# A change to a kernel

A Trainium2 kernel in Tile. Each change is traced through the code before it is run; then its result is given, and at the end why.

## The inputs

From the reference program:

~~~python
D_MODEL = 1024
BATCH = 1
SEQ = 256
DEPTH = 1
N_HEADS = 8
QK_NOPE_DIM = 64
QK_ROPE_DIM = 32
V_HEAD_DIM = 64
Q_LORA_RANK = 256
KV_LORA_RANK = 256
ROPE_THETA = 10000.0
ATTN_WIDTH = N_HEADS * V_HEAD_DIM
Q_BLOCK = 128
FOURIER_GROUPS = 8
FOURIER_GROUP_DIM = 64
FOURIER_WIDTH = FOURIER_GROUPS * FOURIER_GROUP_DIM
N_BRANCHES = 2
N_EXPERT_GROUPS = 4
EXPERTS_PER_GROUP = 8
N_EXPERTS = N_EXPERT_GROUPS * EXPERTS_PER_GROUP
TOP_K_INNER = 2
D_EXPERT = 256
N_ADA = 6
EPS = 1e-6
IN_SIZES = (Q_LORA_RANK, KV_LORA_RANK, QK_ROPE_DIM, FOURIER_WIDTH, N_BRANCHES * D_MODEL)
IN_SPLITS = tuple(int(v) for v in np.cumsum(IN_SIZES)[:-1])
IN_COLS = int(sum(IN_SIZES))
DEPTH_2 = 2
GRID_W = 64
CTX_LEN = 256
HEAD_DIM = 64
NA_HEADS = D_MODEL // 2 // HEAD_DIM
NA_WIN_ROWS = 8
NA_WIN_COLS = 16
DIFF_HEAD_DIM = 64
DIFF_V_DIM = 2 * DIFF_HEAD_DIM
DIFF_HEADS = D_MODEL // 2 // DIFF_V_DIM
NA_WIDTH = NA_HEADS * HEAD_DIM
DIFF_QK_WIDTH = DIFF_HEADS * 2 * DIFF_HEAD_DIM
N_MOD = 9
def setup_inputs(seed=0):
    out = dict(first_inputs(seed))
    for name, value in second_inputs(seed + 1).items():
        if name != "x":
            out[name + "_2"] = value
    return out
def setup_inputs(seed=0):
    import zlib
    import numpy as np
    out = dict(_drawn_inputs(seed))
    spreads = {}
    factors = {'g_norm_mix': 8.0,
     'g_q_lat': 8.0,
     'g_kv_lat': 8.0,
     'b_gates': 8.0,
     'g_norm_ffn': 2.821,
     'b_router_group': 6.133,
     'b_router_expert': 8.0,
     'na_rpb_2': 6.134}
    for name, (base, spread) in spreads.items():
        noise = np.random.default_rng([zlib.crc32(name.encode()), seed]).standard_normal(out[name].shape)
        drawn = base * np.exp(spread * noise) if base else spread * noise
        out[name] = __import__('jax').numpy.asarray(drawn.astype(out[name].dtype))
    for name, factor in factors.items():
        out[name] = (out[name] * factor).astype(out[name].dtype)
    return out
~~~

## The kernel

This version passes the check below. Parts that the changes do not touch are left out, as marked.

~~~python
import math
from contextlib import ExitStack, contextmanager, nullcontext
import numpy as np
import concourse.bass as bass
import concourse.tile as tile
from concourse import mybir
F32 = mybir.dt.float32
F32R = mybir.dt.float32r
I32 = mybir.dt.int32
ALU = mybir.AluOpType
AF = mybir.ActivationFunctionType
AX = mybir.AxisListType
# ... lines 13 to 20 left out
def shape_constants():
# ... lines 22 to 35 left out
    slot = 128.0 * np.arange(16)[None, :] + np.arange(128)[:, None]
# ... lines 37 to 48 left out
    c["K_iota"] = np.broadcast_to(np.arange(256), (128, 256)).astype(f).copy()
# ... lines 50 to 56 left out
SMALL = (("b_sh1", "b_sc1"), ("g_mix",), ("g_q",), ("g_kv",), [f"g2_{i}{j}" for i in range(2) for j in range(3)], ("subln",),
         [f"conv{j}" for j in range(3)])
# ... lines 59 to 63 left out
class Pool:
    def __init__(self, p, bufs):
        self.p, self.bufs = p, bufs
    def tile(self, shape, dt, tag=None, name=None, bufs=1):
        tag = tag or name
        return self.p.tile(list(shape), dt, tag=tag, name=name or tag, bufs=self.bufs.get(tag, bufs))
class Turns:
    def __init__(self, *pools):
        self.n = {}
        self.use(*pools)
    def use(self, *pools):
        self.pools = [(p[0], p[2:]) for p in pools for _ in range(p[1])]
    def tile(self, shape, dt, tag):
# ... lines 77 to 83 stand in the diff
    def __getitem__(self, idx):
        a, c = idx
        j = c.start // 256
        return self.parts[j][a, slice(c.start - 256 * j, c.stop - 256 * j)]
class Background:
    def __init__(self):
        self.q, self.done, self.frac, self.hold = [], set(), 0.0, 0
        self.ctx = nullcontext
    def add(self, name, gen):
        self.q.append((name, gen))
    def step(self, n=1.0):
        if self.hold:
            self.hold -= 1
            return
        self.frac += n
        while self.frac >= 1 and self.q:
# ... lines 100 to 102 left out
    def one(self):
        name, gen = self.q[0]
        try:
            with self.ctx():
                next(gen)
        except StopIteration:
            self.q.pop(0)
            self.done.add(name)
    def need(self, *names):
        while not all(n in self.done for n in names):
            self.one()
def body(tc, A, out, dbg=None, stop=None):
    nc = tc.nc
    V, S, P, PE = nc.vector, nc.scalar, nc.gpsimd, nc.tensor
# ... lines 117 to 121 left out
    def pool(stack, name, bufs=None, **k):
        return Pool(stack.enter_context(tc.tile_pool(name=name, bufs=1, **k)), bufs or {})
    cst = pool(es, "cst")
    xp = pool(es, "xp", dict(x=2))
    rawp = pool(es, "raw", dict(raw=RAW))
    bcp = pool(es, "bc", dict(bc=2))
    sm = pool(es, "sm", {})
    xhp = pool(es, "xh", dict(xh=2))
    psp = pool(es, "ps", dict(mm=4, fl=2, tr=2), space=bass.MemoryType.PSUM)
    drp = pool(es, "dr", {}, space=bass.MemoryType.DRAM)
    accp = pool(es, "acc", dict(acc=2))
    e0 = es.enter_context(ExitStack())
    c0p = pool(e0, "c0")
    nmm = [0, 6]
    def pmm(shape=(128, 512), dt=F32):
        nmm[0] = (nmm[0] + 1) % nmm[1]
        return psp.tile(shape, dt, tag="mm" if nmm[0] < 4 else "fl")
    def pfl(shape=(128, 512), dt=F32):
        return psp.tile(shape, dt, tag="fl")
    def ptr(shape=(128, 512), dt=F32):
        return psp.tile(shape, dt, tag="tr")
    def half(h):
        return slice(512 * h, 512 * h + 512)
    def tok(t):
        return slice(128 * t, 128 * t + 128)
# ... lines 147 to 149 left out
    for i in range(3):
        S.activation(cact[:, i, :], cc[:, i, :], AF.Silu)
    cs1 = c0p.tile([128, 8, 32], F32, name="cs1")
    cs2 = c0p.tile([128, 8, 32], F32, name="cs2")
    for t_, cols in ((cs1, [0]), (cs2, [1, 2])):
        V.memset(t_, 0.0)
        for i, ci in enumerate(cols):
# ... lines 157 to 176 left out
    where = {}
# ... lines 178 to 182 left out
    colv = cst.tile([128, ncol], F32, name="colv")
    def gcol(name):
        c0, n = where[name]
        return colv[:, c0:c0 + n]
    bg, fl = Background(), Background()
    rows = {}
    def gemv_pe(w2d, c0, st):
        ps = pmm()
        wv = w2d.rearrange("(p j) n -> p j n", j=8)
        for j in range(8):
            raw = rawp.tile([128, 1024], F32, tag="raw")
# ... lines 194 to 205 left out
        for pg in gemv_pe(w2d, c0, cs1 if n == 1 else cs2):
# ... lines 207 to 217 left out
    def gemv(w2d, c0, b1d, cidx, early):
        accs = []
        for _ in cidx:
            acc = accp.tile([128, 1024], F32, tag="acc")
# ... lines 222 to 225 left out
        for j in range(8):
            raw = (rawp if early else mrawp).tile([128, 1024], F32, tag="raw")
# ... lines 228 to 231 left out
    def section(name, w2d, c0, b1d, cidx, early=False):
        for accs in gemv(w2d, c0, b1d, cidx, early):
            yield
        for i, acc in enumerate(accs):
# ... lines 236 to 238 left out
            for h in range(2):
                hi = sm.tile([128, 512], F32R, tag="rhi")
                lo = sm.tile([128, 512], F32R, tag="rlo")
                S.copy(hi, acc[:, half(h)])
                V.tensor_tensor(lo, acc[:, half(h)], hi.bitcast(F32), op=ALU.subtract)
                ps = ptr((1, 512))
                PE.matmul(ps, one_r, hi, start=True, stop=False)
                PE.matmul(ps, one_r, lo, start=False, stop=True)
                S.copy(rs[:, half(h)], ps)
            P.dma_start(row, rs)
    def want(name, *a, pe=False, **k):
        bg.add(name, (section_pe if pe else section)(name, *a, **k))
# ... lines 251 to 254 left out
    def ab(nsh, nsc, i, g, tag):
        st = sm.tile([16, 128], F32, name="abst", bufs=2)
        nc.sync.dma_start(st[0:8], rows[nsh, i].rearrange("o (k p) -> (o k) p", p=128))
        nc.sync.dma_start(st[8:16], rows[nsc, i].rearrange("o (k p) -> (o k) p", p=128))
        ps = ptr((128, 16))
        PE.transpose(ps, st, ident[:16, :16])
        r = sm.tile([128, 2, 8], F32, name=tag, bufs=2)
        V.scalar_tensor_tensor(r[:, 0, :], ps[:, 8:16], 1.0, g, op0=ALU.add, op1=ALU.mult)
        V.tensor_copy(r[:, 1, :], ps[:, 0:8])
        return r
    def rsqrt(v, n):
        z = sm.tile([128, n], F32, name=f"rs_z{n}", bufs=3)
        w = sm.tile([128, n], F32, name=f"rs_w{n}", bufs=3)
        vs = [v]
        for i in range(2):
            q = sm.tile([128, n], F32, name=f"rs_q{i}{n}", bufs=3)
            vs.append(q)
        V.tensor_scalar(z.bitcast(I32), v.bitcast(I32), 1, None, op0=ALU.arith_shift_right)
        V.tensor_scalar(z.bitcast(I32), z.bitcast(I32), -1, 0x5f3759df, op0=ALU.mult, op1=ALU.add)
        for i in range(2):
            V.tensor_scalar(vs[i + 1], v, 0.25 ** (i + 1), None, op0=ALU.mult)
        for q in vs:
# ... lines 277 to 283 left out
    def rms(xt, perm=False):
        xh = xhp.tile([128, 1024], F32, tag="xh")
        r = rms_r(xt, xh)
        if perm:
            V.tensor_scalar(xh.rearrange("t (j p) -> t j p", j=8), xt.rearrange("t (p j) -> t j p", j=8), r, -0.125, op0=ALU.mult, op1=ALU.mult)
        else:
            for h in range(2):
                V.tensor_scalar(xh[:, half(h)], xt[:, half(h)], r, -0.125, op0=ALU.mult, op1=ALU.mult)
        return xh
    def rms_r(xt, tmp):
        ss = sm.tile([128, 2], F32, name="ss", bufs=3)
        for h in range(2):
            S.activation(tmp[:, half(h)], xt[:, half(h)], AF.Square, scale=1.0 / 32, accum_out=ss[:, h:h + 1])
# ... lines 297 to 299 left out
    def tr4(src, k0, nk=4, alloc=ptr):
        ps = alloc((128, nk, 128))
        for k in range(nk):
            PE.transpose(ps[:, k, :], src[:, 128 * (k0 + k):128 * (k0 + k) + 128], ident)
        return ps
    def affine(i, dst, src, a, b):
        if i % 2:
            return V.tensor_scalar(dst, src, a, b, op0=ALU.mult, op1=ALU.add)
        return S.activation(dst, src, AF.Identity, scale=a, bias=b)
    def split(src, hi, lo):
        S.copy(hi, src)
        return V.tensor_tensor(lo, src, hi.bitcast(F32), op=ALU.subtract)
    def xpair(w, ntok, tag="xT"):
# ... lines 313 to 328 stand in the diff
        return w2d[128 * k0:128 * (k0 + nk), c0:c0 + n].rearrange("(k p) n -> p k n", p=128)
    def wtile(w, w2d, k0, nk, c0, n, rawp=rawp):
        ws = w2d if isinstance(w2d, tuple) else (w2d,)
        step = 1024 // (n * len(ws)) or 1
        res = []
        for k in range(0, nk, step):
            m = min(step, nk - k)
            raw = rawp.tile([128, m, n * len(ws)], F32, tag="raw")
            for j, src in enumerate(ws):
                nc.sync.dma_start(raw[:, :, n * j:n * j + n], wrows(src, k0 + k, m, c0, n))
            hi = w.tile([128, m, n * len(ws)], F32R, tag="whi")
            lo = w.tile([128, m, n * len(ws)], F32R, tag="wlo")
            split(raw, hi, lo)
            res += [(hi[:, i], lo[:, i]) for i in range(m)]
        return res
    def mm3(ps, xh, xl, wh, wl, start, stop):
        PE.matmul(ps, xh, wh, start=start, stop=False)
        PE.matmul(ps, xh, wl, start=False, stop=False)
        PE.matmul(ps, xl, wh, start=False, stop=stop)
    @contextmanager
    def after(*ops):
        with ExitStack() as st_:
            for op in ops:
                st_.enter_context(tc.issue_after(op.ins))
            yield
    def tick(rate):
        bg.step(rate)
        fl.step(FLD)
    def proj(w, xT, w2d, c0, n, groups, rate=0.0, pre=None, blocks=None, ws=None):
        blocks = blocks or list(range(0, len(xT), 4))
        last = blocks[-1] + 3
        res = {}
        ws = ws or {}
        for g, tts in enumerate(groups):
            for t in tts:
                res[t] = pmm((128, n))
            for kb in blocks:
                if g == 0:
                    tick(rate)
                    if kb not in ws:
                        ws[kb] = wtile(w, w2d, kb, 4, c0, n)
                for i in range(4):
                    for t in tts:
                        xh, xl = xT[kb + i]
                        mm3(res[t], xh[:, tok(t)], xl[:, tok(t)], *ws[kb][i], kb + i == blocks[0], kb + i == last and pre is None)
# ... lines 374 to 379 stand in the diff
        if s is None:
            V.tensor_tensor(tm, ps, gate[:, cs_], op=ALU.mult)
        else:
            V.scalar_tensor_tensor(tm, ps, s, gate[:, cs_], op0=ALU.mult, op1=ALU.mult)
        V.tensor_tensor(xt[:, cs_], xt[:, cs_], tm, op=ALU.add)
    w_ada, b_ada, w_fin, b_fin = A["w_ada"][0], A["b_ada"][0], A["w_ada_final"], A["b_ada_final"]
    mw, mb = A["mod_w_2"], A["mod_b_2"]
    x = [xp.tile([128, 1024], F32, tag="x") for _ in range(2)]
    ab1 = cst.tile([128, 2, 8], F32, name="ab1")
    bm = sm.tile([128, 8], F32, name="bm")
    for s_ in (1, 0):
        for ps in gemv_pe(w_ada, 1024 * s_, cs1):
            pass
        cp = sm.tile([128, 512], F32, tag=("rlo", "rhi")[s_])
        S.copy(cp, ps)
        if s_:
# ... lines 396 to 401 left out
            ps = ptr((128, ncol))
            PE.transpose(ps, stag, ident[:ncol, :ncol])
            V.tensor_copy(colv, ps)
            tri_r = c0p.tile([128, 128], F32R, tag="stag")
            V.tensor_copy(tri_r, tri)
            V.scalar_tensor_tensor(bm, gcol("b_sc1"), 1.0, gcol("g_mix"), op0=ALU.add, op1=ALU.mult)
        pk = ptr((128, 4, 2))
        for k in range(4):
            PE.matmul(pk[:, k, :], cp[:, tok(k)], sel[:, :, 0], start=True, stop=True)
        ps = pk.rearrange("p k h -> p h k")
        dst = ab1[:, 1 - s_, :].rearrange("p (h k) -> p h k", h=2)
        if s_:
            V.tensor_tensor(dst, ps, gcol("g_mix").rearrange("p (h k) -> p h k", h=2), op=ALU.mult)
            V.tensor_tensor(ab1[:, 0, :], ab1[:, 0, :], bm, op=ALU.add)
        else:
            V.tensor_tensor(dst, ps, gcol("b_sh1").rearrange("p (h k) -> p h k", h=2), op=ALU.add)
    srcs = {"a": (w_ada, b_ada, [0]), "f": (w_fin, b_fin, [0]), "m": (mw[0], mb[0], [1, 2])}
    for n, src, s_, on_pe in FIRST:
        w_, b_, ci = srcs[src]
        want(n, w_, 1024 * s_, b_, ci, **{"pe" if on_pe else "early": True})
    for i in range(2):
        for s_ in range(0 if i else 3, 9):
            want(f"m{i}_{s_}", mw[i], 1024 * s_, mb[i], [1, 2] if i == 0 and s_ < 5 else [1])
    e1 = es.enter_context(ExitStack())
    w = pool(e1, "w1", dict(whi=4, wlo=4, xTh=2, xTl=2, zn=2, qk=2, pr=2, pT=3, acc=1))
    w_in = A["w_in"][0]
    ws = {kb: wtile(w, w_in, kb, 4, 0, 512) for kb in (0, 4)}
    uT = norm_T(w, x, ab1, pmm)
# ... lines 430 to 434 left out
    split(brow, bh, bl)
# ... lines 436 to 446 left out
    parts = []
    rest = 2 * math.pi
    for _ in range(3):
        e = math.floor(math.log2(rest)) - 7
        q = math.floor(rest / 2.0 ** e) * 2.0 ** e
        parts.append(q)
        rest -= q
    parts.append(float(np.float32(rest)))
    MAGIC = 12582912.0
    for i, shift in enumerate([math.pi / 2, 0.0]):
# ... lines 457 to 459 left out
        V.tensor_scalar(kk, kk, MAGIC, None, op0=ALU.add)
# ... lines 461 to 476 left out
        V.tensor_tensor(ta, x1, cb, op=ALU.mult)
        V.tensor_tensor(tb, x2, sb, op=ALU.mult)
        V.tensor_tensor(td, x2, cb, op=ALU.mult)
        V.tensor_tensor(te, x1, sb, op=ALU.mult)
        V.tensor_tensor(dst[:, :, :, 0:16], ta, tb, op=ALU.subtract)
        V.tensor_tensor(dst[:, :, :, 16:32], td, te, op=ALU.add)
    bg.hold = 2
# ... lines 484 to 497 left out
    V.tensor_scalar(ss, ss, EPS, None, op0=ALU.add)
# ... lines 499 to 503 left out
    znT = accp.tile([128, 4, 256], F32, tag="acc")
    c0 = where["g_q"][0]
    for t in range(2):
        ps = tr4(zn[t], 0)
# ... lines 508 to 526 left out
        ps = pmm()
# ... lines 528 to 530 left out
        ps = pmm()
# ... lines 532 to 537 left out
    fin = [xhp.tile([128, 512], F32, tag="xh") for _ in range(2)]
    for t in range(2):
        S.copy(fin[t], psf[t])
    cs = accp.tile([128, 2, 512], F32, tag="acc")
# ... lines 542 to 544 left out
        ps = pmm()
# ... lines 546 to 556 left out
    def gate_chunk(g):
# ... lines 558 to 560 left out
        pss = proj(w, uT, w_in, 1056 + 512 * g, 512, [[0, 1]], R1, pre)
# ... lines 562 to 565 left out
    for hp in range(4):
        pTs = []
        for h in (2 * hp, 2 * hp + 1):
# ... lines 569 to 578 left out
            bg.step(BGH)
# ... lines 580 to 584 left out
            for t in range(2):
                ex = S.activation(pr[:, t, :], ps[:, t, :], AF.Exp, scale=scale, bias=nm[:, t:t + 1], accum_out=sums[:, t:t + 1])
# ... lines 587 to 589 left out
            pp = ptr((128, 2, 256))
# ... lines 591 to 594 left out
            if h % 2:
                S.copy(pT, pp)
# ... lines 597 to 599 left out
        po = pmm((128, 256))
# ... lines 601 to 605 left out
        split(po, *pair)
# ... lines 607 to 609 left out
    for h in range(2):
        for t in range(2):
            gh = gates[t].rearrange("p (b n) -> p b n", b=2)[:, :, half(h)]
            with tc.issue_after(ex.ins):
                S.activation(gh, gh, AF.Sigmoid)
# ... lines 615 to 621 left out
    bg.need("sh2", "sc2")
# ... lines 623 to 628 left out
    V.scalar_tensor_tensor(A2, A2, 1.0, g2, op0=ALU.add, op1=ALU.mult)
    mrg = [w.tile([128, 1024], F32, tag="qk"[t] + "f") for t in range(2)]
    mT = xpair(w, 256)
    for h in range(2):
        pa = proj(w, aT, A["w_branch_attn"][0], 512 * h, 512, [[0, 1]], R1)
        pf = proj(w, fT, A["w_branch_fourier"][0], 512 * h, 512, [[0, 1]], R1)
        for t in range(2):
            tm = w.tile([128, 512], F32, tag="pr")
            V.tensor_tensor(mrg[t][:, half(h)], pa[t], gates[t][:, 512 * h:512 * h + 512], op=ALU.mult)
            V.tensor_tensor(tm, pf[t], gates[t][:, 1024 + 512 * h:1536 + 512 * h], op=ALU.mult)
            V.tensor_tensor(mrg[t][:, half(h)], mrg[t][:, half(h)], tm, op=ALU.add)
            ps = tr4(mrg[t], 4 * h)
            split(ps, mT[h][0][:, :, tok(t)], mT[h][1][:, :, tok(t)])
    bg.need("gt1")
    gt1 = bcrow("gt1")
    mT = percol(mT)
    for h in range(2):
        po = proj(w, mT, A["w_out"][0], 512 * h, 512, [[0], [1]] if h else [[0, 1]], R1)
        for t in range(2):
            resid(w, x[t], half(h), po[t], gt1)
    bg.need("m0_0", "m0_1")
    mdc = ab("m0_0", "m0_1", 1, gcol("g2_00"), "md1")
    e1.close()
    if stop == "h1":
        dbg2("h", x)
        return es.close()
    ff = pool(es, "ff", dict(whi=FFB, wlo=FFB, xTh=2, xTl=2), side="right")
    xcp = pool(es, "xc", dict(xc=2), side="right")
# ... lines 657 to 663 stand in the diff
    xq = [(w.tile([128, 1024], F32R, name=f"xqh{t}"), w.tile([128, 1024], F32R, name=f"xql{t}")) for t in range(2)]
    slotid = w.tile([128, 16], F32, name="slotid")
    nc.sync.dma_start(slotid, A["K_misc"][:, 512 + NROW + 4:])
    xhs, affs = [], []
    for t in range(2):
        xh = rms(x[t], perm=True)
        for b in range(2):
            ps = tr4(xh, 4 * b)
# ... lines 672 to 674 left out
        xhs.append(xh)
    for t in range(2):
        nc.sync.dma_start(xc[t], A["ctx_2"][0, tok(t), :])
    def st(shape, name):
        return w.tile(shape, F32, name=name)
# ... lines 680 to 690 left out
        V.tensor_reduce(mx, v, axis=AX.X, op=ALU.max)
        V.tensor_tensor(oh, v, bro(mx, n), op=ALU.is_equal)
        V.tensor_tensor(oh, oh, rowc(desc, n), op=ALU.mult)
        mi = st([128, 2], name + "i")
        V.tensor_reduce(mi, oh, axis=AX.X, op=ALU.max)
        V.tensor_tensor(oh, oh, bro(mi, n), op=ALU.is_equal)
# ... lines 697 to 712 left out
    ps = ptr((128, 3, 32))
# ... lines 714 to 722 left out
    V.tensor_tensor(dsl, dsl, ovf, op=ALU.add)
# ... lines 724 to 730 left out
    with after(*affs):
        for t in range(2):
            split(xhs[t], *xq[t])
    def router_rest():
        dia = w.tile([128, 4, 128], F32, tag="csg")
        V.tensor_tensor(dia, ident.rearrange("p (o n) -> p o n", o=1).to_broadcast([128, 4, 128]),
                        dd.rearrange("p (a o) -> p a o", o=1).to_broadcast([128, 4, 128]), op=ALU.mult)
        pd = pmm()
        PE.matmul(pd, ones, dia.rearrange("p a n -> p (a n)"), start=True, stop=True)
        S.copy(drow, pd.rearrange("p (i n) -> p i n", i=2))
# ... lines 741 to 743 left out
        V.tensor_tensor(e2_, m2, m1, op=ALU.subtract)
# ... lines 745 to 747 left out
        V.tensor_reduce(den, gex, axis=AX.X, op=ALU.add)
# ... lines 749 to 773 left out
        V.tensor_scalar(tmp, a0, s1, None, op0=ALU.is_equal)
        return V.scalar_tensor_tensor(dst, a1, s2, tmp, op0=ALU.is_equal, op1=ALU.add)
    def load_gu(e_gate, e_up, b):
        raw = ering.tile([128, 2, 2, 256], F32, tag="raw")
# ... lines 778 to 780 left out
    def load_dn(e_down, s_):
        raw = ering.tile([128, 1024], F32, tag="raw")
        nc.sync.dma_start(raw, e_down.rearrange("(p s) n -> p s n", s=2)[:, s_])
        return raw
    def hidden(pg, wcol, pre="", bufs=2):
        sg = w.tile([128, 256], F32, tag=pre + "sg", bufs=bufs)
        S.activation(sg, pg[:, 0:256], AF.Silu)
        hh = w.tile([128, 2, 128], F32, tag=pre + "hh", bufs=bufs)
# ... lines 789 to 791 left out
    def hidden_T(hh, pre="", bufs=2):
        ps = ptr((128, 2, 128))
        for s_ in range(2):
            PE.transpose(ps[:, s_, :], hh[:, s_, :], ident)
        hT = w.tile([128, 2, 128], F32, tag=pre + "hT", bufs=bufs)
        V.tensor_copy(hT, ps)
        return hT
    def gather(g):
        for t in range(2):
            tmp = w.tile([128, 256], F32, tag="oh2")
            Sg = w.tile([128, 256], F32R, tag="Sg")
            last = onehot(Sg, tmp, iota, iota, ddg[:, t, g:g + 1], ddg[:, 2 + t, g:g + 1])
# ... lines 804 to 817 left out
        ps = ptr((128, 2, 2))
# ... lines 819 to 827 left out
    def overflow():
        most = nc.values_load(cnt_i[0:1, 0:1], min_val=0, max_val=T)
        with tc.If(most > CAP):
# ... lines 831 to 841 left out
            with tc.For_i(0, NE, 1) as e:
# ... lines 843 to 850 left out
                gu = [s_[ed].rearrange("o (p j) n -> p (o j) n", j=8) for s_ in (wg_, wu_)]
                dn_ = wd_[ed].rearrange("o (p s) n -> p (o s) n", s=2)
                for t in range(2):
                    pg = ptr()
                    for k in range(8):
# ... lines 856 to 860 left out
                        PE.matmul(pg.rearrange("p (g n) -> p g n", g=2), ot, ow, start=k == 0, stop=k == 7)
                    hT = hidden_T(hidden(pg, we[:, t:t + 1], "o_", 1), "o_", 1)
                    for h in range(2):
                        py = ptr()
                        for f in range(2):
                            ow = w.tile([128, 512], F32, tag="o_w", bufs=2)
                            nc.sync.dma_start(ow, dn_[:, f, half(h)])
                            PE.matmul(py, hT[:, f, :], ow, start=f == 0, stop=f == 1)
                        resid(w, x[t], half(h), py, gt2, tag="o_w")
    hid = drp.tile([128, 22, 256], F32, name="hid")
    def ctx_up():
        wg, wu = A["ffn_w_gate_2"][0, 0], A["ffn_w_up_2"][0, 0]
        for fc in range(0, 22, 2):
            pss = []
            for src in (wg, wu):
                ps = pfl((128, 2, 256))
                ws = wtile(ff, src, 0, 8, 128 * fc, 256, ering)
                for s_ in range(2):
                    for k, (wh, wl) in enumerate(ws):
                        xh, xl = cT[k]
                        PE.matmul(ps[:, s_, :], wh[:, tok(s_)], xh, start=k == 0, stop=False)
                        PE.matmul(ps[:, s_, :], wh[:, tok(s_)], xl, start=False, stop=False)
                        PE.matmul(ps[:, s_, :], wl[:, tok(s_)], xh, start=False, stop=k == 7)
                pss.append(ps)
                if src is wg:
                    sg = w.tile([128, 2, 256], F32, tag="csg")
                    S.activation(sg, ps, AF.Silu)
                    yield
            V.tensor_tensor(sg, pss[1], sg, op=ALU.mult)
            P.dma_start(hid[:, fc:fc + 2, :], sg)
            yield
    hhs = []
    def expert_down(p):
        wdn = [[load_dn(wd_[e], s_) for e in (2 * p, 2 * p + 1)] for s_ in range(2)]
        hT = hidden_T(hhs[p])
# ... lines 896 to 899 left out
        for h in range(2):
            py = pmm()
            for f in range(2):
                for i in range(2):
                    sl = slice(64 * i, 64 * i + 64)
                    PE.matmul(py[sl, :], hT[:, f, sl], wdn[f][i][:, half(h)], start=f == 0, stop=f == 1)
            ys.append([w.tile([128, 512], F32R, tag=tag) for tag in ("yh", "yl")])
            split(py, *ys[h])
        for h in range(2):
            for t in range(2):
                ps = pmm()
                for i in range(2):
                    PE.matmul(ps, ST[:, tok(t)], ys[h][i], start=i == 0, stop=i == 1)
                resid(w, x[t], half(h), ps, gt2, tag="csg")
    Ss, XGs = [[] for _ in range(8)], [[] for _ in range(8)]
    for g in range(8):
        ins = gather(g)
        if g == 0:
            with after(ins[0]):
                router_rest()
                cT = norm_T(ff, xc, mdc)
            fl.add("up", ctx_up())
        slot_weights(g)
        XG = XGs[g]
        for pl in range(2):
# ... lines 925 to 936 stand in the diff
                    nc.sync.dma_start(dst, src.to_broadcast([128, 1024]))
                V.scalar_tensor_tensor(scb, scb, 1.0, gfb, op0=ALU.add, op1=ALU.mult)
                V.tensor_scalar(scb, scb, -0.125, None, op0=ALU.mult)
                mdx = ab("m0_0", "m0_1", 0, gcol("g2_00"), "md0")
            es_ = (2 * p, 2 * p + 1)
            wgu = [[load_gu(wg_[e], wu_[e], b) for e in es_] for b in range(4)]
            pg = pmm()
            for k in range(8):
                for i in range(2):
                    sl = slice(64 * i, 64 * i + 64)
                    PE.matmul(pg[sl, :].rearrange("p (g n) -> p g n", g=2), XG[k][:, 128 * pl + 64 * i:128 * pl + 64 * i + 64],
                              wgu[k // 2][i][:, :, k % 2, :], start=k == 0, stop=k == 7)
            hhs.append(hidden(pg, wslot[:, p:p + 1]))
            fl.step(FLR)
            if p >= LAG:
                expert_down(p - LAG)
            fl.step(FLR)
            if "shf" not in bg.done:
                bg.step(BGE)
    for p in range(16 - LAG, 16):
        expert_down(p)
        fl.step(FLR)
    fl.need("up")
    def final_norm():
        for t in range(2):
            xh = xhp.tile([128, 1024], F32, tag="xh")
            r = rms_r(x[t], xh)
            for h in range(2):
                V.scalar_tensor_tensor(xh[:, half(h)], x[t][:, half(h)], r, scb[:, half(h)], op0=ALU.mult, op1=ALU.mult)
                V.tensor_tensor(x[t][:, half(h)], xh[:, half(h)], shb[:, half(h)], op=ALU.add)
    def ctx_down():
        for h in range(2):
            ps = [pfl() for _ in range(2)]
            for f in range(0, 22, 2):
                hr = rawp.tile([128, 2, 256], F32, tag="raw")
                nc.sync.dma_start(hr, hid[:, f:f + 2, :])
                hi, lo = (w.tile([128, 2, 256], F32R, tag="csg") for _ in range(2))
                split(hr, hi, lo)
                for k, (wh, wl) in enumerate(wtile(wp, A["ffn_w_down_2"][0, 0], f, 2, 512 * h, 512)):
                    for t in range(2):
                        mm3(ps[t], hi[:, k, tok(t)], lo[:, k, tok(t)], wh, wl, f + k == 0, f + k == 21)
                yield
            if h == 0:
                bg.need("m0_2")
# ... lines 981 to 994 stand in the diff
                for t in range(2):
                    V.tensor_tensor(hs[t], pu[t], hs[t], op=ALU.mult)
            else:
                pgu = [pmm() for _ in range(2)]
                for kb in (0, 4):
                    tick(rate)
                    for k, (wh, wl) in enumerate(wtile(wp, (wg, wu), kb, 4, 128 * fc, 256)):
                        xh, xl = xT[kb + k]
                        for t in range(2):
                            mm3(pgu[t], xh[:, tok(t)], xl[:, tok(t)], wh, wl, kb + k == 0, kb + k == 7)
                for t in range(2):
                    S.activation(hs[t][:, 0:256], pgu[t][:, 0:256], AF.Silu)
                    V.tensor_tensor(hs[t][:, 0:256], pgu[t][:, 256:512], hs[t][:, 0:256], op=ALU.mult)
            for s2 in range(0, nf, 2):
                pt = ptr((128, 2, 256))
# ... lines 1010 to 1063 stand in the diff
    fl.add("down", ctx_down())
    for _ in range(FL0):
        fl.one()
# ... lines 1067 to 1079 stand in the diff
    lv = mrawp.tile([128, 4, 64], F32, tag="raw")
    nc.sync.dma_start(lv.rearrange("p a d -> p (a d)"), A["diff_lambda_2"].rearrange("o a d -> o (a d)").to_broadcast([128, 256]))
    lp = w.tile([128, 2, 64], F32, name="lp")
    V.tensor_tensor(lp, lv[:, 0:4:2, :], lv[:, 1:4:2, :], op=ALU.mult)
    ls = w.tile([128, 2], F32, name="ls")
    V.tensor_reduce(ls, lp, axis=AX.X, op=ALU.add)
    S.activation(ls, ls, AF.Exp)
# ... lines 1087 to 1090 left out
    V.tensor_scalar(subg, gcol("subln"), 1.0 - lam_init, None, op0=ALU.mult)
    rt = w.tile([128, 2, 2, 32], F32, name="rt2")
    nc.sync.dma_start(rt, A["K_rope2"].rearrange("(t p) i f -> p t i f", p=128))
    colout = w.tile([128, 64], I32, name="colout")
    nc.sync.dma_start(colout, A["K_colout"])
    flip = w.tile([128, 128], F32, name="flip")
# ... lines 1097 to 1110 stand in the diff
                continue
            tk = xhp.tile([128, 512], F32, tag="xh")
            if n[1] == "b" and t < 2:
                x1, x2 = (ps.rearrange("p (h f two) -> p h f two", two=2, f=32)[:, :, :, i] for i in range(2))
                d1, d2 = (tk.rearrange("p (h f two) -> p h f two", two=2, f=32)[:, :, :, i] for i in range(2))
                cb, sb = (rt[:, t, i:i + 1, :].to_broadcast([128, 8, 32]) for i in range(2))
# ... lines 1117 to 1122 left out
            else:
                S.copy(tk, ps)
            pt = tr4(tk, 0)
            V.tensor_copy((qT if n[0] == "q" else kT)[n][:, :, tok(t)], pt)
    qkv("kb", 2048)
    qkv("qb", 1536)
# ... lines 1129 to 1132 left out
    for h in range(4):
        pT = xcp.tile([128, 4, 256], F32, tag="xc")
        for t in range(2):
            prs, rs = [], []
            for m in range(2):
                ps = pmm()
                ms = slice(64 * m, 64 * m + 64)
                PE.matmul(ps, qT["qb"][ms, h, tok(t)], kT["kb"][ms, h, :], start=True, stop=True)
# ... lines 1141 to 1145 left out
                S.activation(pr, ps, AF.Exp, scale=0.125, bias=nm, accum_out=su)
# ... lines 1147 to 1152 left out
            S.copy(pT[:, :, tok(t)], tr4(prs[0], 0))
        po = pmm((128, 2, 128))
# ... lines 1155 to 1157 left out
        for t in range(2):
            S.activation(dn[t][:, tok(h)], po[:, t, :], AF.Square, scale=128.0 ** -0.5, accum_out=ss8[:, 4 * t + h:4 * t + h + 1])
# ... lines 1160 to 1163 left out
    mT = xpair(w, 256)
    V.tensor_scalar(ss8, ss8, EPS, None, op0=ALU.add)
    r8 = rsqrt(ss8, 8)
    for t in range(2):
        for h in range(4):
            V.tensor_scalar(dn[t][:, tok(h)], dn[t][:, tok(h)], r8[:, 4 * t + h:4 * t + h + 1], -0.125, op0=ALU.mult, op1=ALU.mult)
        ps = tr4(dn[t], 0)
        u = ff.tile([128, 4, 128], F32, tag="u", bufs=2)
        V.tensor_scalar(u, ps, subg, None, op0=ALU.mult)
        split(u, mT[1][0][:, :, tok(t)], mT[1][1][:, :, tok(t)])
    rpb = A["na_rpb_2"]
    for hp in range(4):
        pTs = [xcp.tile([128, 4, 256], F32, tag="xc") for _ in range(2)]
# ... lines 1177 to 1187 left out
        for t in range(2):
            for i in range(2):
                ps = pmm()
                ms = slice(64 * i, 64 * i + 64)
                j0 = 2 - 2 * t
                PE.matmul(ps, qT["qa"][ms, hp, tok(t)], kT["ka"][ms, hp, :], start=True, stop=False)
# ... lines 1194 to 1199 left out
                S.activation(pr, ps, AF.Exp, scale=0.125, bias=nm, accum_out=su)
                V.reciprocal(su, su)
                V.tensor_scalar(pr, pr, su, None, op0=ALU.mult)
                S.copy(pTs[i][:, :, tok(t)], tr4(pr, 0))
        po = pmm((128, 256))
        for c in range(4):
            for i in range(2):
                h = 2 * hp + i
                PE.matmul(po[64 * i:64 * i + 64, :], vv["va"][c][:, 64 * h:64 * h + 64], pTs[i][:, c, :], start=c == 0, stop=c == 3)
        split(po, mT[0][0][:, hp, :], mT[0][1][:, hp, :])
# ... lines 1210 to 1271 stand in the diff
    V.tensor_scalar(fgb, fgb, -0.125, None, op0=ALU.mult)
    for t in range(2):
        xh = xhp.tile([128, 1024], F32, tag="xh")
        r = rms_r(x[t], xh)
# ... lines 1276 to 1281 stand in the diff
BGH = 1.5
# ... lines 1283 to 1289 stand in the diff
        'w_branch_attn', 'w_branch_fourier', 'b_gates', 'w_out', 'g_norm_ffn', 'w_router_group', 'b_router_group',
        'w_router_expert', 'b_router_expert', 'w_expert_gate', 'w_expert_up', 'w_expert_down', 'w_ada_final',
        'b_ada_final', 'g_norm_final', 'c_2', 'ctx_2', 'c_ctx_2', 'mod_w_2', 'mod_b_2', 'norm_g_2', 'ffn_w_gate_2',
        'ffn_w_up_2', 'ffn_w_down_2', 'attn_w_in_2', 'attn_w_out_2', 'na_rpb_2', 'diff_lambda_2', 'diff_subln_g_2',
        'conv_w_in_2', 'conv_w_out_2', 'conv_w_2', 'final_g_2']
_OUTS = [((1, 256, 1024), 'float32')]
def kernel(**inputs):
    import concourse.bacc as _bacc
    import concourse.tile as _tile
    from concourse.bass_utils import run_bass_kernel_spmd as _run
    nc = _bacc.Bacc("TRN2", target_bir_lowering=False, num_devices=1)
    arrays, A = {}, {}
# ... lines 1302 to 1304 left out
    for name, a in given.items():
        arrays[f"in_{name}_dram"] = a
        A[name] = nc.dram_tensor(f"in_{name}_dram", a.shape, mybir.dt.from_np(a.dtype), kind="ExternalInput").ap()
    shape, dtype = _OUTS[0]
    out = nc.dram_tensor("out_0_dram", shape, mybir.dt.from_np(np.dtype(dtype)), kind="ExternalOutput").ap()
# ... lines 1310 to 1313 left out
~~~

## The check

Each version is built for the chip and then run in the instruction-level simulator with its race detector on. The run must end, and the outputs must be finite and agree with the reference within bounds. A version can fail by a data race, a semaphore race, a deadlock, NaN or inf, wrong values, a read of memory that it has not written, or a refusal by the build. The simulator fills memory that was never written with NaN and refuses most reads of bytes that still belong to an earlier tile. Tile gives a tile its slot at its first write; tiles of one tag take their slots in the order in which the code first writes them, while other ready work may be reordered; a deadlock over slots is found when the kernel is built.

## Change 1, to the kernel above

~~~diff
--- before.py
+++ after.py
@@ -77,7 +77,9 @@
         i = self.n.get(tag, 0)
         self.n[tag] = i + 1
         p, own = self.pools[i % len(self.pools)]
-        return p.tile(shape, dt, tag=own[0] if own else tag)
+        if own:
+            tag = own[0].get(tag, tag)
+        return p.tile(shape, dt, tag=tag)
 class Joined:
     def __init__(self, *parts):
         self.parts = parts
@@ -313,16 +315,26 @@
         return [(w.tile([128, 4, ntok], F32R, tag=tag + "h"), w.tile([128, 4, ntok], F32R, tag=tag + "l")) for _ in range(2)]
     def percol(pairs):
         return [(hi[:, k, :], lo[:, k, :]) for hi, lo in pairs for k in range(4)]
-    def norm_T(w, xx, mod, alloc=ptr, wu=None):
-        pairs = xpair(w, 256)
+    def norm_steps(pairs, w, xx, mod, alloc=ptr):
         for t in range(2):
             xh = rms(xx[t])
             for b in range(2):
+                yield
                 ps = tr4(xh, 4 * b, alloc=alloc)
-                u = (wu or w).tile([128, 4, 128], F32, tag="u", bufs=2)
+                u = w.tile([128, 4, 128], F32, tag="u", bufs=2)
                 for k in range(4):
                     affine(k, u[:, k, :], ps[:, k, :], mod[:, 0, 4 * b + k:4 * b + k + 1], mod[:, 1, 4 * b + k:4 * b + k + 1])
                 last = split(u, pairs[b][0][:, :, tok(t)], pairs[b][1][:, :, tok(t)])
+        return last
+    def norm_T(w, xx, mod, alloc=ptr, wx=None):
+        pairs = xpair(wx or w, 256)
+        steps = norm_steps(pairs, w, xx, mod, alloc)
+        while True:
+            try:
+                next(steps)
+            except StopIteration as end:
+                last = end.value
+                break
         bg.ctx = lambda: tc.issue_after(last.ins)
         return percol(pairs)
     def wrows(w2d, k0, nk, c0, n):
@@ -374,6 +386,24 @@
             if pre is not None:
                 for t in tts:
                     pre(res[t])
+        return res
+    def proj_turns(w, xT, parts, n, tail, rate=0.0, blocks=(0, 4)):
+        res = [[pmm((128, n)) for _ in parts] for t in range(2)]
+        items = [(kb, j) for kb in blocks for j in range(len(parts))]
+        if blocks[-1] == blocks[0] + 4 and tail == len(items):
+            items = [(kb, j) for j in range(len(parts)) for kb in blocks]
+        ws = {}
+        def block(kb, j, tts):
+            for i in range(4):
+                for t in tts:
+                    xh, xl = xT[kb + i]
+                    mm3(res[t][j], xh[:, tok(t)], xl[:, tok(t)], *ws[kb, j][i], kb == blocks[0] and i == 0, kb == blocks[-1] and i == 3)
+        for n_, (kb, j) in enumerate(items):
+            tick(rate)
+            ws[kb, j] = wtile(w, parts[j][0], kb, 4, parts[j][1], n)
+            block(kb, j, (0, 1) if n_ < len(items) - tail else (0,))
+        for kb, j in items[len(items) - tail:]:
+            block(kb, j, (1,))
         return res
     def resid(w, xt, cs_, ps, gate, s=None, tag="pr", bufs=2):
         tm = w.tile([128, 512], F32, tag=tag, bufs=bufs)
@@ -657,7 +687,7 @@
     e2 = es.enter_context(ExitStack())
     w = pool(e2, "w2", dict(raw=EW, Sg=2, yh=YB, yl=YB, XG=XGN, csg=3))
     nmm[1] = 4
-    ering = Turns((rawp, RAW), (w, EW), (accp, 2, "acc"))
+    ering = Turns((rawp, RAW), (w, EW), (accp, 2, dict(raw="acc")))
     xc = [xcp.tile([128, 1024], F32, tag="xc") for _ in range(2)]
     tT = [w.tile([128, 4, 256], F32, tag="raw") for _ in range(2)]
     tT_d = drp.tile([128, 8, 256], F32, name="tT_d")
@@ -925,12 +955,12 @@
             p = 2 * g + pl
             if p == PIF:
                 overflow()
-                ering.use((rawp, RAW), (w, EW), (accp, 2, "acc"), (xhp, 2, "xh"))
+                ering.use((rawp, RAW), (w, EW), (accp, 2, dict(raw="acc")), (xhp, 2, dict(raw="xh")))
             if p == 14:
                 ering.use((rawp, RAW), (w, EW))
             if p == 10:
                 bg.need("scf", "shf")
-                ering.use((rawp, RAW), (w, EW), (xhp, 2, "xh"))
+                ering.use((rawp, RAW), (w, EW), (xhp, 2, dict(raw="xh")))
                 scb, shb = (accp.tile([128, 1024], F32, tag="acc") for _ in range(2))
                 gfb = ering.tile([128, 1024], F32, tag="raw")
                 for dst, src in ((scb, rows["scf", 0]), (shb, rows["shf", 0]), (gfb, A["g_norm_final"].rearrange("(o n) -> o n", o=1))):
@@ -981,14 +1011,19 @@
                 gate = bcrow("m0_2", 1)
             for t in range(2):
                 resid(w, xc[t], half(h), ps[t], gate, 0.5)
-    def ffn(i, f, xT, gate, rate):
+    def ffn(i, f, xT, gate, rate, between=None):
         wg, wu, wd = A["ffn_w_gate_2"][i, f], A["ffn_w_up_2"][i, f], A["ffn_w_down_2"][i, f]
         hT = []
         for fc in range(0, 22, 4):
             nf = min(4, 22 - fc)
             hs = [w.tile([128, 512], F32, tag="sg", bufs=3) for _ in range(2)]
-            if nf == 4:
-                pg = proj(wp, xT, wg, 128 * fc, 512, [[0, 1]] if fc else [[0], [1]], rate)
+            if fc == 0:
+                res = proj_turns(wp, xT, [(wg, 0), (wu, 0)], 512, 4, rate)
+                for t in range(2):
+                    S.activation(hs[t], res[t][0], AF.Silu)
+                    V.tensor_tensor(hs[t], res[t][1], hs[t], op=ALU.mult)
+            elif nf == 4:
+                pg = proj(wp, xT, wg, 128 * fc, 512, [[0, 1]], rate)
                 for t in range(2):
                     S.activation(hs[t], pg[t], AF.Silu)
                 pu = proj(wp, xT, wu, 128 * fc, 512, [[0, 1]], rate)
@@ -1010,54 +1045,46 @@
                 for t in range(2):
                     for s_ in range(2):
                         PE.transpose(pt[:, s_, tok(t)], hs[t][:, tok(s2 + s_)], ident)
-                hi = w.tile([128, 2, 256], F32R, tag="hTh")
-                lo = w.tile([128, 2, 256], F32R, tag="hTl")
+                hi, lo = htile(2)
                 split(pt, hi, lo)
                 hT += [(hi[:, s_], lo[:, s_]) for s_ in range(2)]
-        if callable(gate):
-            gate = gate()
+        if between:
+            between()
+        gate = gate()
         ps = [[pmm() for _ in range(2)] for _ in range(2)]
         ws = []
+        def down(t, h, k):
+            mm3(ps[t][h], hT[k][0][:, tok(t)], hT[k][1][:, tok(t)], ws[k][0][:, half(h)], ws[k][1][:, half(h)], k == 0, k == 22 - 1)
         tail = 22 - 2 * TAIL
         for kb in range(0, 22, 2):
             if kb < tail:
                 tick(rate)
             ws += wtile(wp, wd, kb, 2, 0, 1024)
             if kb < tail:
-                order = [(t, kb + k) for k in range(2) for t in range(2)]
-            elif kb == 22 - 2:
-                order = [(t, k) for t in range(2) for k in range(tail, 22)]
-            else:
-                continue
-            for t, k in order:
-                hh, hl = hT[k]
-                for h in range(2):
-                    mm3(ps[t][h], hh[:, tok(t)], hl[:, tok(t)], ws[k][0][:, half(h)], ws[k][1][:, half(h)], k == 0, k == 22 - 1)
+                for k in range(kb, kb + 2):
+                    for t in range(2):
+                        for h in range(2):
+                            down(t, h, k)
         for t in range(2):
             for h in range(2):
+                for k in range(tail, 22):
+                    down(t, h, k)
                 resid(w, x[t], half(h), ps[t][h], gate, 0.5)
     e3 = es.enter_context(ExitStack())
-    def lat_ffn(i, f, s0, g, rate, first=None):
-        nonlocal w, wp
+    def htile(n, F=F32R):
+        return [w.tile([128, 2, 256], F, tag="hT" + "hl"[i % 2]) for i in range(n)]
+    def lat_ffn(i, f, s0, g, rate, first=None, between=None):
         names = [f"m{i}_{s0 + j}" for j in range(3)]
-        bg.need(*names[0:2])
-        md = first[0] if first else ab(*names[0:2], 0, gcol(g), "md0")
         def gate():
             bg.need(names[2])
             return bcrow(names[2])
-        if not first:
-            gt = gate()
-            xT = norm_T(ff, x, md)
-            bg.hold = 4
+        if first:
+            xT = first
         else:
-            xT, gt = first[1], gate
-        w = pool(e3, f"wf{i}{f}", dict(whi=4 - FFB, wlo=4 - FFB, hTh=11, hTl=11, csg=2))
-        wp = Turns((ff, FFB), (w, 4 - FFB))
-        ffn(i, f, xT, gt, rate)
-        if first:
-            fl.need("down")
-            nmm[1] = 6
-        e3.close()
+            bg.need(*names[0:2])
+            xT = norm_T(ff, x, ab(*names[0:2], 0, gcol(g), "md0"))
+            bg.hold = HOLD
+        ffn(i, f, xT, gate, rate, between)
     final_norm()
     xT = norm_T(ff, x, mdx)
     wp = Turns((ff, FFB))
@@ -1067,13 +1094,24 @@
     e2.close()
     e0.close()
     mrawp = pool(es, "mraw", dict(raw=3))
-    lat_ffn(0, 0, 0, "g2_00", BG2, (mdx, xT))
+    w = pool(e3, "wf00", dict(whi=4 - FFB, wlo=4 - FFB, hTh=11, hTl=11, csg=2))
+    wp = Turns((ff, FFB), (w, 4 - FFB))
+    md = cT = None
+    def ctx_norm():
+        nonlocal md, cT
+        bg.need("m0_3", "m0_4")
+        md = [ab("m0_3", "m0_4", j, gcol("g2_01"), f"md{j}") for j in range(2)]
+        pairs = xpair(ff, 256)
+        yield from norm_steps(pairs, ff, xc, md[1])
+        cT = percol(pairs)
+    lat_ffn(0, 0, 0, "g2_00", BG2, xT, lambda: fl.add("ctx", ctx_norm()))
+    fl.need("ctx")
+    nmm[1] = 6
+    e3.close()
     if stop == "f00":
         dbg2("x", x); dbg2("xc", xc)
         return es.close()
-    bg.need("m0_3", "m0_4")
-    md = [ab("m0_3", "m0_4", j, gcol("g2_01"), f"md{j}") for j in range(2)]
-    bg.hold = 4
+    bg.hold = HOLD
     w = pool(e3, "w4", dict(whi=AWB - FFB, wlo=AWB - FFB, xTh=2, xTl=2, pr=3, va=4, vb=4))
     wp = Turns((ff, FFB), (w, AWB - FFB))
     lam_init = 0.8 - 0.6 * math.exp(0.0)
@@ -1097,14 +1135,13 @@
     nc.sync.dma_start(flip, A["K_flip"])
     neg = w.tile([128, 64], F32, name="neg")
     P.memset(neg, -8e30)
-    cT = norm_T(w, xc, md[1], wu=ff)
-    xT = [tuple(Joined(*p_) for p_ in zip(*pairs)) for pairs in zip(norm_T(ff, x, md[0]), cT)]
+    xT = [tuple(Joined(*p_) for p_ in zip(*pairs)) for pairs in zip(norm_T(ff, x, md[0], wx=w), cT)]
     qT = {n: w.tile([128, 4, 256], F32, name=n) for n in ("qa", "qb")}
     kT = {n: w.tile([128, 4, 512], F32, name=n) for n in ("ka", "kb")}
     vv = {n: [w.tile([128, 512], F32, tag=n) for _ in range(4)] for n in ("va", "vb")}
     w_ai = A["attn_w_in_2"][0]
     def qkv(n, c0):
-        pss = proj(wp, xT, w_ai, c0, 512, [[0, 1]] if n[0] == "q" else [[0, 1], [2, 3]], BG3)
+        pss = proj(wp, xT, w_ai, c0, 512, [[0, 1]] if n[0] == "q" else [[2, 3], [0, 1]], BG3)
         for t, ps in pss.items():
             if n[0] == "v":
                 S.copy(vv[n][t], ps)
@@ -1210,62 +1247,62 @@
     mT = percol(mT)
     bg.need("m0_5")
     gt = bcrow("m0_5")
-    for h in range(2):
-        pss = proj(wp, mT, A["attn_w_out_2"][0], 512 * h, 512, [[0], [1]] if h else [[0, 1]], BG3, blocks=[4, 0])
-        for t in range(2):
-            resid(w, x[t], half(h), pss[t], gt)
+    wp.use((ff, FFB), (w, AWB - FFB), (w, 1, dict(whi="qb", wlo="kb")))
+    res = proj_turns(wp, mT, [(A["attn_w_out_2"][0], 512 * h) for h in range(2)], 512, ATAIL, BG3, (4, 0))
+    for t in range(2):
+        for h in range(2):
+            resid(w, x[t], half(h), res[t][h], gt)
     e3.close()
     if stop == "attn":
         dbg2("x", x)
         return es.close()
+    w = pool(e3, "wf", dict(whi=4 - FFB, wlo=4 - FFB, hTh=11, hTl=11, sg=4))
+    wp = Turns((ff, FFB), (w, 4 - FFB), (xcp, 1, dict(whi="xc", wlo="xc")))
     lat_ffn(0, 1, 6, "g2_02", BG4)
     lat_ffn(1, 0, 0, "g2_10", BG4)
     bg.need("m1_3", "m1_4")
     md = ab("m1_3", "m1_4", 0, gcol("g2_11"), "md0")
-    bg.hold = 4
-    w = pool(e3, "w5", dict(whi=4 - FFB, wlo=4 - FFB))
-    wp = Turns((ff, FFB), (w, 4 - FFB))
     xT = norm_T(ff, x, md)
+    bg.hold = HOLD
     w_ci = A["conv_w_in_2"][0]
-    uT = w.tile([128, 8, 258], F32, name="uT")
-    P.memset(uT[:, :, 0:1], 0.0)
-    P.memset(uT[:, :, 257:258], 0.0)
-    vT = w.tile([128, 8, 256], F32, name="vT")
+    vT = []
     for h in range(2):
-        uk = [w.tile([128, 512], F32, tag="uk", bufs=4) for t in range(2)]
-        pc = proj(wp, xT, w_ci, 1024 + 512 * h, 512, [[0, 1]], 1.0)
-        for t in range(2):
-            S.copy(uk[t], pc[t])
-        ph = proj(wp, xT, w_ci, 2048 + 512 * h, 512, [[0, 1]], 1.0)
-        for t in range(2):
-            V.tensor_tensor(uk[t], ph[t], uk[t], op=ALU.mult)
-            S.copy(uT[:, 4 * h:4 * h + 4, 1 + 128 * t:129 + 128 * t], tr4(uk[t], 0))
-        for k in range(4 * h, 4 * h + 4):
-            for j in range(3):
-                c0 = where[f"conv{j}"][0] + k
-                cw = colv[:, c0:c0 + 1]
-                if j == 0:
-                    V.tensor_scalar(vT[:, k, :], uT[:, k, 0:256], cw, None, op0=ALU.mult)
-                else:
-                    V.scalar_tensor_tensor(vT[:, k, :], uT[:, k, j:j + 256], cw, vT[:, k, :], op0=ALU.mult, op1=ALU.add)
-    mT2 = xpair(w, 256, "m")
+        uk = [w.tile([128, 512], F32, tag="sg", bufs=3) for t in range(2)]
+        parts = [(w_ci, 1024 + 512 * h), (w_ci, 2048 + 512 * h)]
+        res = proj_turns(wp, xT, parts, 512, 0 if h else 4, BG5)
+        us, vs = htile(2, F32), htile(2, F32)
+        for t in range(2):
+            S.copy(uk[t], res[t][0])
+            V.tensor_tensor(uk[t], res[t][1], uk[t], op=ALU.mult)
+            pt = tr4(uk[t], 0)
+            for i in range(2):
+                S.copy(us[i][:, :, tok(t)], pt[:, 2 * i:2 * i + 2, :])
+        for k in range(4):
+            u, v = us[k // 2][:, k % 2, :], vs[k // 2][:, k % 2, :]
+            cw = [gcol(f"conv{j}")[:, 4 * h + k:4 * h + k + 1] for j in range(3)]
+            V.tensor_scalar(v, u, cw[1], None, op0=ALU.mult)
+            V.scalar_tensor_tensor(v[:, 1:256], u[:, 0:255], cw[0], v[:, 1:256], op0=ALU.mult, op1=ALU.add)
+            V.scalar_tensor_tensor(v[:, 0:255], u[:, 1:256], cw[2], v[:, 0:255], op0=ALU.mult, op1=ALU.add)
+        vT += vs
+    mT2 = []
     for h in range(2):
-        pb = proj(wp, xT, w_ci, 512 * h, 512, [[0, 1]], 1.0)
-        for t in range(2):
-            bgt = w.tile([128, 512], F32, tag="uk", bufs=4)
+        pb = proj(wp, xT, w_ci, 512 * h, 512, [[0, 1]], BG5)
+        ms = [htile(2) for _ in range(2)]
+        for t in range(2):
+            bgt = w.tile([128, 512], F32, tag="sg", bufs=3)
             S.copy(bgt, pb[t])
             ps = tr4(bgt, 0)
             u = ff.tile([128, 4, 128], F32, tag="u", bufs=2)
-            V.tensor_tensor(u, ps, vT[:, 4 * h:4 * h + 4, tok(t)], op=ALU.mult)
-            split(u, mT2[h][0][:, :, tok(t)], mT2[h][1][:, :, tok(t)])
+            for i in range(2):
+                V.tensor_tensor(u[:, 2 * i:2 * i + 2, :], ps[:, 2 * i:2 * i + 2, :], vT[2 * h + i][:, :, tok(t)], op=ALU.mult)
+                split(u[:, 2 * i:2 * i + 2, :], *(m[:, :, tok(t)] for m in ms[i]))
+        mT2 += [(hi[:, s_], lo[:, s_]) for hi, lo in ms for s_ in range(2)]
     bg.need("m1_5")
     gt = bcrow("m1_5")
-    mT2 = percol(mT2)
-    for h in range(2):
-        pss = proj(wp, mT2, A["conv_w_out_2"][0], 512 * h, 512, [[0], [1]] if h else [[0, 1]], 1.0)
-        for t in range(2):
-            resid(w, x[t], half(h), pss[t], gt)
-    e3.close()
+    res = proj_turns(wp, mT2, [(A["conv_w_out_2"][0], 512 * h) for h in range(2)], 512, CTAIL, BG5)
+    for t in range(2):
+        for h in range(2):
+            resid(w, x[t], half(h), res[t][h], gt)
     lat_ffn(1, 1, 6, "g2_12", BG4)
     fgb = mrawp.tile([128, 1024], F32, tag="raw")
     nc.sync.dma_start(fgb, A["final_g_2"].rearrange("(o n) -> o n", o=1).to_broadcast([128, 1024]))
@@ -1276,6 +1313,7 @@
         for h in range(2):
             V.scalar_tensor_tensor(xh[:, half(h)], x[t][:, half(h)], r, fgb[:, half(h)], op0=ALU.mult, op1=ALU.mult)
             nc.sync.dma_start(out[0, tok(t), half(h)], xh[:, half(h)])
+    e3.close()
     es.close()
 RAW, EW, AWB, FFB, YB = 8, 4, 3, 2, 2
 LAG = 1
@@ -1283,7 +1321,9 @@
 FLR, BGE, FLD, FL0 = 0.6, 1.0, 0.8, 3
 BG1, BG2, BG3, BG4 = 1.5, 1.0, 1.2, 0.8
 PIF = 2
-TAIL = 2
+TAIL, ATAIL, CTAIL = 4, 3, 4
+HOLD = 4
+BG5 = 1.0
 XGN = 9
 FIRST = (("gt1", "a", 2, 1), ("sh2", "a", 3, 1), ("sc2", "a", 4, 1), ("m0_0", "m", 0, 1), ("m0_1", "m", 1, 1), ("gt2", "a", 5, 0), ("m0_2", "m", 2, 1), ("scf", "f", 1, 1), ("shf", "f", 0, 1))
 _INS = ['x', 'c', 'positions', 'w_ada', 'b_ada', 'g_norm_mix', 'w_in', 'g_q_lat', 'g_kv_lat', 'w_uq', 'w_uk', 'w_uv',
~~~

### Trace

1. Diff hunks in order.
 - `Turns.tile`: the third pool entry becomes a tag map.
 - `norm_T`: split into the generator `norm_steps` plus a driver. `wu` goes away and `wx` chooses the pool of the xTh/xTl pair.
 - `proj_turns`: new. Four PSUM tiles from `pmm`, weight tiles whi/wlo, and token half 1 deferred for the last `tail` items.
 - `ering`: three calls adopt the tag map.
 - `ffn`: the `fc == 0` step uses `proj_turns(..., 512, 4, rate)`; hTh/hTl come from `htile`; the down loop defers `k >= tail`; `between` is added.
 - `lat_ffn`: opens no pool. `wf00` is opened outside, and `ctx_norm` is queued on `fl`.
 - Attention: cT sits in ff and xT in `w`; the k/v groups become [[2,3],[0,1]]; the output projection uses `proj_turns` with tags qb/kb as an extra weight slot.
 - One pool `wf` serves the later ffns and the convolution, with the tag xc as a fifth weight slot. The convolution is rewritten without padding.
 - Constants: `TAIL, ATAIL, CTAIL = 4, 3, 4`, HOLD, BG5.

2. `Turns`: `own[0].get(tag, tag)` with `dict(raw="acc")` gives "acc" for "raw", the same tag as before. For `dict(whi="xc", wlo="xc")`, one turn takes two xc tiles of 1024 fp32 words, and `xcp` has xc=2. That fits.

3. `norm_steps`: does the driver lose `last`? `return last` reaches `end.value`, so `bg.ctx` still gets the final split. `ctx_norm` uses `yield from` and sets `md` and `cT` as nonlocals. Is cT written before attention reads it? `fl.need("ctx")` drains the FIFO (down, then ctx) before `e3.close()`. The ff slots xTh=2 that it takes belong to the f00 xT, whose last reads come before `between()`. Closed.

4. Convolution: the old code had `uT[1+t] = u[t]`, so tap j read u[t+j-1]. The new code writes `v = u*cw[1]` over all 256 columns, then adds `u[:, 0:255]*cw[0]` to `v[1:256]` and `u[:, 1:256]*cw[2]` to `v[0:255]`. The borders match zero padding. `vT[2*h+i]` and mT2 keep channel order 4h+2i+s. Tag counts for hTh: 2 per h for us and vs, 2 per h for ms, 8 in all, under 11.

5. k/v order: Joined picks part `c.start // 256`, so t=2,3 read cT. The four `va` tiles have four slots. Values are unchanged.

6. Attention output: the qb tag (4 KiB) and the kb tag (8 KiB) each hold a 4 KiB weight tile, and the last reads of `qT["qb"]` and `kT["kb"]` come earlier in the code. PSUM chains start at kb == 4, i == 0 and stop at kb == 0, i == 3, consistent with blocks (4, 0).

7. Down loop: `tail = 22 - 2*TAIL` = 14. `wtile(wp, wd, kb, 2, 0, 1024)` has step 1, so k=14..21 make 8 whi tiles, while f00 has `(ff, 2), (w, 2)`, four slots. Does k=18 wait for ever? Tile k=14 is released after `down(1, 1, 14)`. That matmul writes ps[1][1], already begun at k=0, and needs nothing from k=18, so it is ready work that may be moved ahead. The passing qkv did likewise: 4 weight tiles on AWB=3 slots with two groups. No cycle is forced here.

8. `proj_turns` in f00, at `fc == 0`: `len(items)` is 4, `tail` is 4 and blocks are (0, 4), so the `if` holds and items become (0,0), (4,0), (0,1), (4,1), written (kb, j). Each `wtile(..., 4, ..., 512)` has step 1024 // 512 = 2, giving two whi and two wlo tiles. All four items first run `(0,)`, and only afterwards `block(kb, j, (1,))`.
 - (0,0): 2 tiles, matmuls start res[0][0].
 - (4,0): 2 tiles, matmuls finish res[0][0]. Four whi tiles are now live, since each is read again by token half 1.
 - (0,1): needs a fifth slot; its matmul is the first write of res[0][1].

9. Can ready work free a slot, as in step 7? The tile of (0,0) is released after `block(0, 0, (1,))`, whose first matmul is the first write of res[1][0]. At this point `nmm[1] = 4` (set at w2, raised to 6 only after this ffn), so `nmm[0] < 4` always holds and all four res tiles carry the tag "mm". Tiles of one tag are first written in code order. That order is res[0][0], res[0][1] (third item), res[1][0], res[1][1]. So the first write of res[1][0] cannot pass the first write of res[0][1].

10. The cycle: res[0][1]'s first write needs weights (0,1); those need a slot of whi; each whi slot is held by (0,0) or (4,0) until the token-half-1 matmuls into res[1][0]; those must follow res[0][1]'s first write. Unlike step 7, the bank to be written has not been opened.

11. Do ctx_down's weights, also drawn from `wp` by `tick`, change this? They take turns in the same four slots. Likely (0,0) and (4,0) fill four slots before (0,1) gets one, or one pool of two blocks earlier. wlo behaves the same. Neither rawp's 8 raw slots nor the xc slot helps: `wp` for f00 is `Turns((ff, FFB), (w, 4 - FFB))`, with no xcp entry.

12. Other calls, briefly. The later `lat_ffn` runs have five slots through xcp, so (0,1) gets its first tile, res[0][1] is opened, and token half 1 may go on. ATAIL=3 is kb-major: (4,0) runs both halves and opens res[0][0] and res[1][0], and (4,1) then has room. CTAIL=4 with five slots resembles the later ffns. Only f00 is short, by one slot.

13. Weighing: indices, convolution borders and lifetimes hold. What remains is the slot cycle at the first gate/up step of the first latent ffn, which follows from the counts (4 slots, 5 tiles needed) and the first-write order of the tag "mm". It does not depend on timing and would show while the kernel is built. The expectation is a deadlock over slots. The doubt is whether the scheduler really holds PSUM first writes to that order.

Verdict before the run: it deadlocks (chance of passing: 27 in 100).

### Result

The version passed the check.

## Why change 1 passed

A near version deadlocked:

~~~text
DeadlockException: Deadlock detected!
Tile raw_11016 (needed by I-11017, InstDMACopy from kernel.py::228) is waiting for a slot of tag 'raw' (without tag= or offset=, a tile's tag is its name) of pool 'mraw' (bufs=3); all of that tag's slots are held by raw_10835, raw_10914, raw_10953.
Tile whi_10456 (needed by I-10458, InstTensorCopy from kernel.py::310) is waiting for a slot of tag 'whi' (without tag= or offset=, a tile's tag is its name) of pool 'ff' (bufs=2); all of that tag's slots are held by whi_10366, whi_10399.
[cut]
~~~

From that version to this one:

~~~diff
--- before.py
+++ after.py
@@ -78,5 +78,7 @@
         self.n[tag] = i + 1
         p, own = self.pools[i % len(self.pools)]
-        return p.tile(shape, dt, tag=own[0] if own else tag)
+        if own:
+            tag = own[0].get(tag, tag)
+        return p.tile(shape, dt, tag=tag)
 class Joined:
     def __init__(self, *parts):
@@ -686,5 +688,5 @@
     w = pool(e2, "w2", dict(raw=EW, Sg=2, yh=YB, yl=YB, XG=XGN, csg=3))
     nmm[1] = 4
-    ering = Turns((rawp, RAW), (w, EW), (accp, 2, "acc"))
+    ering = Turns((rawp, RAW), (w, EW), (accp, 2, dict(raw="acc")))
     xc = [xcp.tile([128, 1024], F32, tag="xc") for _ in range(2)]
     tT = [w.tile([128, 4, 256], F32, tag="raw") for _ in range(2)]
@@ -954,10 +956,10 @@
             if p == PIF:
                 overflow()
-                ering.use((rawp, RAW), (w, EW), (accp, 2, "acc"), (xhp, 2, "xh"))
+                ering.use((rawp, RAW), (w, EW), (accp, 2, dict(raw="acc")), (xhp, 2, dict(raw="xh")))
             if p == 14:
                 ering.use((rawp, RAW), (w, EW))
             if p == 10:
                 bg.need("scf", "shf")
-                ering.use((rawp, RAW), (w, EW), (xhp, 2, "xh"))
+                ering.use((rawp, RAW), (w, EW), (xhp, 2, dict(raw="xh")))
                 scb, shb = (accp.tile([128, 1024], F32, tag="acc") for _ in range(2))
                 gfb = ering.tile([128, 1024], F32, tag="raw")
@@ -1246,5 +1248,5 @@
     bg.need("m0_5")
     gt = bcrow("m0_5")
-    wp.use((ff, FFB), (w, AWB - FFB), (w, 1, "xTh"), (w, 1, "xTl"))
+    wp.use((ff, FFB), (w, AWB - FFB), (w, 1, dict(whi="qb", wlo="kb")))
     res = proj_turns(wp, mT, [(A["attn_w_out_2"][0], 512 * h) for h in range(2)], 512, ATAIL, BG3, (4, 0))
     for t in range(2):
@@ -1256,5 +1258,5 @@
         return es.close()
     w = pool(e3, "wf", dict(whi=4 - FFB, wlo=4 - FFB, hTh=11, hTl=11, sg=4))
-    wp = Turns((ff, FFB), (w, 4 - FFB), (xcp, 1, "xc"))
+    wp = Turns((ff, FFB), (w, 4 - FFB), (xcp, 1, dict(whi="xc", wlo="xc")))
     lat_ffn(0, 1, 6, "g2_02", BG4)
     lat_ffn(1, 0, 0, "g2_10", BG4)
~~~

The weak place is the attention output projection, whose weights borrow a slot through `wp.use`. Its left operand is `mT = xpair(w, 256)`, which fills both slots of `xTh` and both of `xTl` and is read until the last matmul.

The near version borrowed those tags: `(w, 1, "xTh"), (w, 1, "xTl")`. With `own[0]`, hi and lo of one turn both went to that tag. Two turns in every five then needed slots that `mT` held, and `mT` is released only by matmuls that need those weights. That is a cycle of slots. The message fits: `whi_10456` waits in `ff` while `whi_10366` and `whi_10399` hold its two slots, likely because their matmuls are stuck behind a tile on a borrowed tag. `raw_11016` in `mraw` is likely a consequence. No tile on `xTh` or `xTl` is in the printed part; the other changed lines give the same tags as before, so `wp.use` is the only line of the diff that changes what the kernel does.

Here `dict(whi="qb", wlo="kb")` lends slots of `qT["qb"]` and `kT["kb"]`, last read in the head loop before, and gives hi and lo one tag each. A 4 KiB weight tile fits both. Four turns then serve eight tiles: `(4,0)` frees two at once, and `(4,1)` frees its two after token half 1, whose PSUM tile has no unopened predecessor. The rule, a slot is reused only after its holder's last reader, comes from the message and Tile's rules.

On a chip. No chip run of this version is shown, and a pass in the simulator leaves that open.

The trace in hindsight. Steps 8 and 10 to 12 went wrong: "(0,0) and (4,0) fill four slots before (0,1) gets one". The count of four `whi` slots was right, but items (0,0) and (4,0) do not fill them: `tick` lets `ctx_down` take a turn of `wp` before each of the first three items. The order rule does hold back the first write of `res[1][0]`, even though `mm` has four slots for the four result tiles, since tiles of one tag take their slots in the order in which the code first writes them. The near version has the same `proj_turns` call in that ffn, and nothing printed from its message names an `mm` tile.

Step 6 visited the decisive place and closed it rightly by last reads, but did not count turns or ask which tags `mT` holds. Step 12 did not follow the wait of item (0,1) in the output projection: its tiles need the slots of (4,1), freed by `block(4, 1, (1,))`.

Step 11's "one pool of two blocks earlier" says nothing definite. Step 13 rested its verdict on the same cycle, so its claim that the deadlock "does not depend on timing" falls with it.

To carry over. When weights borrow another tag's slots, check that the tag's current tiles are not operands of the very matmuls that wait for those weights. A suspected slot cycle must be counted with every tile that takes turns in the same slots, here also those of `ctx_down`.
